# A change to a kernel

A Trainium2 kernel in Tile for eight cores. Each change is traced through the code before it is run; then its result is given, and at the end why.

## The inputs

From the reference program:

~~~python
D_MODEL = 1024
BATCH = 1
SEQ = 256
DEPTH = 2
D_MIX = D_MODEL
D_A = D_MIX // 4
H_A = 4
HD_A = D_A // H_A
CHUNK = 128
D_B = D_MIX // 2
H_B = 4
DH_B = D_B // (2 * H_B)
D_C = D_MIX // 4
G_C = 4
GD_C = D_C // G_C
POOL_WINDOWS = (2, 4, 8, 16)
D_IN = 2 * D_A + 3 * D_B + D_C
Q_BLOCK = 128
NUM_BUCKETS = 32
MAX_EXACT = NUM_BUCKETS // 2
MAX_DISTANCE = 128
D_FF = 2816
N_EXPERTS = 8
TOP_K = 2
D_FF_EXPERT = 3584
N_DENSE = (DEPTH + 1) // 2
N_MOE = DEPTH // 2
ALPHA = (2 * DEPTH) ** 0.25
BETA = (8 * DEPTH) ** -0.25
EPS = 1e-5
kernel_name = "hybrid_gmlp_diffattn_pool_moe_deepnorm"
F32 = jnp.float32
_drawn_inputs = setup_float32
def setup_float32(seed: int = 0) -> dict:
    key = jax.random.key(0)
    ks = jax.random.split(key, 24)
    nrm = lambda k, shape, sc: jax.random.normal(k, shape, F32) * sc
    return {
        "x": nrm(ks[0], (BATCH, SEQ, D_MODEL), 1.0),
        "w_in": nrm(ks[1], (DEPTH, D_MODEL, D_IN), D_MODEL ** -0.5),
        "w_out": nrm(ks[2], (DEPTH, D_MIX, D_MODEL), BETA * D_MIX ** -0.5),
        "gmlp_ws": nrm(ks[3], (DEPTH, H_A, CHUNK, CHUNK), CHUNK ** -0.5),
        "gmlp_bs": 1.0 + nrm(ks[4], (DEPTH, H_A, CHUNK), 0.02),
        "lam_q1": nrm(ks[5], (DEPTH, DH_B), 0.1),
        "lam_k1": nrm(ks[6], (DEPTH, DH_B), 0.1),
        "lam_q2": nrm(ks[7], (DEPTH, DH_B), 0.1),
        "lam_k2": nrm(ks[8], (DEPTH, DH_B), 0.1),
        "diff_subln_g": 1.0 + nrm(ks[9], (DEPTH, 2 * DH_B), 0.02),
        "rel_bias": nrm(ks[10], (NUM_BUCKETS, H_B), 0.5),
        "pool_w": nrm(ks[11], (DEPTH, G_C, GD_C, GD_C), GD_C ** -0.5),
        "pool_scale": 1.0 + nrm(ks[12], (DEPTH, D_C), 0.1),
        "ln1_g": 1.0 + nrm(ks[13], (DEPTH, D_MODEL), 0.02),
        "ln1_b": nrm(ks[14], (DEPTH, D_MODEL), 0.02),
        "ln2_g": 1.0 + nrm(ks[15], (DEPTH, D_MODEL), 0.02),
        "ln2_b": nrm(ks[16], (DEPTH, D_MODEL), 0.02),
        "ffn_w1": nrm(ks[17], (N_DENSE, D_MODEL, D_FF), D_MODEL ** -0.5),
        "ffn_w3": nrm(ks[18], (N_DENSE, D_MODEL, D_FF), D_MODEL ** -0.5),
        "ffn_w2": nrm(ks[19], (N_DENSE, D_FF, D_MODEL), BETA * D_FF ** -0.5),
        "router_w": nrm(ks[20], (N_MOE, D_MODEL, N_EXPERTS), D_MODEL ** -0.5),
        "moe_w1": nrm(ks[21], (N_MOE, N_EXPERTS, D_MODEL, D_FF_EXPERT), D_MODEL ** -0.5),
        "moe_w3": nrm(ks[22], (N_MOE, N_EXPERTS, D_MODEL, D_FF_EXPERT), D_MODEL ** -0.5),
        "moe_w2": nrm(ks[23], (N_MOE, N_EXPERTS, D_FF_EXPERT, D_MODEL), BETA * D_FF_EXPERT ** -0.5),
    }
def setup_float32(seed=0):
    import zlib
    import numpy as np
    out = dict(_drawn_inputs(seed))
    spreads = {}
    factors = {'gmlp_bs': 26.165, 'lam_q1': 2.706, 'diff_subln_g': 7.128, 'pool_scale': 3.912}
    for name, (base, spread) in spreads.items():
        noise = np.random.default_rng([zlib.crc32(name.encode()), seed]).standard_normal(out[name].shape)
        drawn = base * np.exp(spread * noise) if base else spread * noise
        out[name] = __import__('jax').numpy.asarray(drawn.astype(out[name].dtype))
    for name, factor in factors.items():
        out[name] = (out[name] * factor).astype(out[name].dtype)
    return out
def setup_inputs():
    return {k: jnp.asarray(v).astype(jnp.bfloat16) for k, v in setup_float32(0).items()}
~~~

## The kernel

This version passes the check below. Parts that the changes do not touch are left out, as marked.

~~~python
import math
import numpy as np
import ml_dtypes
from concourse import mybir, bass
BF = mybir.dt.bfloat16
F32 = mybir.dt.float32
U32 = mybir.dt.uint32
I32 = mybir.dt.int32
ACT = mybir.ActivationFunctionType
ALU = mybir.AluOpType
AX = mybir.AxisListType
ALPHA = 4.0 ** 0.25
EPS = 1e-5
NEG = -1e30
ALL8 = ("core_a", "core_b", "hbm")
HEAD = ("core_a", "core_b")
GROUPS = [list(range(8))]
PUMP = ((2, 10, 2, 9), (2,))
def input_shard_spec():
    return {
        "gmlp_ws": (None, HEAD, None, None),
        "gmlp_bs": (None, HEAD, None),
# ... lines 23 to 32 left out
def _bucket(d):
    if d < 16:
        return d
    v = 16 + int(math.log(np.float32(d) / 16) / math.log(128 / 16) * 16)
    return min(v, 31)
def _tables():
    cst = np.zeros((128, 7, 128), np.float32)
    cst[:, 0] = np.eye(128)
    cst[:, 1] = np.eye(128)[::-1]
    cst[:, 2] = 1.0 / 1024
    cst[:, 3] = 1.0 / 128
    cst[:, 4] = np.triu(np.ones((128, 128)), 1)
    cst[:, 5] = 1.0
    cst[:8, 6, 0:8] = np.triu(np.ones((8, 8)), 1)
    cst[:8, 6, 8:16] = np.triu(np.ones((8, 8)), 0)
    oh = np.zeros((2, 33, 2, 256), np.float32)
    for c in range(2):
        for j in range(256):
            d = 127 - j
            oh[c, _bucket(d) if d >= 0 else 32, 0, j] = 1
            d = 255 - j
            oh[c, _bucket(d) if c == 1 else 32, 1, j] = 1
    pm = np.zeros((8, 128, 2, 128), np.float32)
    for pid in range(8):
        h, c = divmod(pid, 2)
# ... lines 58 to 69 left out
def kernel(tc, ins, outs):
    nc = tc.nc
    out = outs[0]
    V, S, T, G, Q = nc.vector, nc.scalar, nc.tensor, nc.gpsimd, nc.sync
# ... lines 74 to 82 left out
    with st:
        wp = st.enter_context(tc.sbuf_pool(name="wp", bufs=1))
        sp = st.enter_context(tc.sbuf_pool(name="sp", bufs=1))
        EW = 7168 + 4096
        mega = wp.tile([128, 8, EW], BF, name="mega")
        def carve(e, lo, n, pat, **kw):
            return mega[:, e, lo:lo + n].rearrange(pat, **kw)
        early = [0]
        def E(shape, dt=BF):
            n = int(np.prod(shape[1:])) * (2 if dt == F32 else 1)
            lo = early[0]
            early[0] = lo + (n + 15) // 16 * 16
            assert early[0] <= EW
            a = mega[0:shape[0], 7, lo:lo + n]
            if dt == F32:
                a = a.bitcast(F32)
            names = "bcdefg"[:len(shape) - 1]
            return a.rearrange(f"p ({' '.join(names)}) -> p {' '.join(names)}", **dict(zip(names, shape[1:]))) if len(shape) > 2 else a
# ... lines 101 to 104 left out
        wo1 = wp.tile([128, 2, 1024], BF, name="wo1")
        wo = [carve(6, 7680, 2048, "p (k n) -> p k n", k=2), wo1[:]]
        cst = wp.tile([128, 7, 128], BF, name="cst")
        S.dma_start(out=cst[:], in_=cst_d[:, :, :])
        ident, anti, o1024, o128, tri, ones, tri8 = (cst[:, i, :] for i in range(7))
        rel = wp.tile([33, 1], BF, name="rel")
        V.memset(rel[32:33, :], NEG)
        S.dma_start(out=rel[0:32, :], in_=ins["rel_bias"][:, :])
        oh = E([33, 512], BF)
        S.dma_start(out=oh[:], in_=oh_d[bass.ds(cc_, 1), :, :, :].rearrange("o p a b -> (o p) (a b)"))
# ... lines 115 to 118 left out
        GRP = ((0, 128, 512), (128, 128, 1024), (448, 64, 256), (384, 64, 0), (256, 128, 1536), (512, 64, 2048))
        def load_wi(l, lo, hi):
            src = ins["w_in"][l, :, :].rearrange("(k p) n -> p k n", p=128)
            return [Q.dma_start(out=wi[l][:, :, off:off + n], in_=src[:, :, bass.ds(hh * n + base, n)]) for off, n, base in GRP[lo:hi]]
# ... lines 123 to 127 left out
        S.dma_start(out=lnrow[64:66, :], in_=ins["diff_subln_g"][:, :])
# ... lines 129 to 132 left out
        S.dma_start(out=wsn[:], in_=ins["gmlp_ws"][:, 0, :, :].rearrange("l t s -> t l s"))
        bsr = E([1, 2, 128], BF)
        G.dma_start(out=bsr[:], in_=ins["gmlp_bs"][:, :, :].rearrange("l o t -> o l t"))
        pm = E([128, 2, 128], BF)
        G.dma_start(out=pm[:], in_=pm_d[bass.ds(pid, 1), :, :, :].rearrange("o p a b -> (o p) a b"))
        pw = E([64, 2, 64], BF)
        G.dma_start(out=pw[:], in_=ins["pool_w"][:, 0, :, :].rearrange("l c d -> c l d"))
        psr = wp.tile([128, 2], BF, name="psr")
        G.dma_start(out=psr[64:128, :], in_=ins["pool_scale"][:, :].rearrange("l d -> d l"))
        def load_wo(l):
            w = ins["w_out"][l, :, :]
            held.append(Q.dma_start(out=wo[l][0:64, 0, :], in_=w[bass.ds(hh * 64, 64), :]))
            held.append(Q.dma_start(out=wo[l][64:128, 0, :], in_=w[bass.ds(hh * 64 + 768, 64), :]))
            held.append(Q.dma_start(out=wo[l][:, 1, :], in_=w[bass.ds(hh * 128 + 256, 128), :]))
# ... lines 147 to 150 left out
        held.append(Q.dma_start(out=f1, in_=ins["ffn_w1"][0, :, :].rearrange("(k p) n -> p k n", p=128)))
        held.append(Q.dma_start(out=f3, in_=ins["ffn_w3"][0, :, :].rearrange("(k p) n -> p k n", p=128)))
        held.append(Q.dma_start(out=f2[:, 0:2, :], in_=ins["ffn_w2"][0, 0:256, :].rearrange("(k p) n -> p k n", p=128)))
        held.append(Q.dma_start(out=f2[0:96, 2, :], in_=ins["ffn_w2"][0, 256:352, :]))
        rw = wp.tile([128, 8, 8], BF, name="rw")
        S.dma_start(out=rw[:], in_=ins["router_w"][0, :, :].rearrange("(k p) n -> p k n", p=128))
# ... lines 157 to 159 left out
        def pump(n, after=None):
            for i in range(min(n, len(pending))):
                d = pending.pop(0)()
                if after is not None and i < 3:
                    tc.add_manual_dep(d.ins, after.ins.name, dinfo, reason="pace")
                if len(issued) >= 3:
                    tc.add_manual_dep(d.ins, issued[-3].ins.name, dinfo, reason="pace")
                issued.append(d)
        def later(out, in_):
            pending.append(lambda: Q.dma_start(out=out, in_=in_))
        def load_moe(e):
            w13 = carve(e, 0, 7168, "p (k j n) -> p k j n", k=8, j=2)
            w2 = mega[0:112, e, 7168:EW].rearrange("p (k n) -> p k n", k=4)
            for j, n in enumerate(("moe_w1", "moe_w3")):
                src = ins[n][0, e, :, :].rearrange("(k p) n -> p k n", p=128)
                for k in range(0, 8, 4):
                    later(w13[:, k:k + 4, j, :], src[:, k:k + 4, :])
            src = ins["moe_w2"][0, e, :, :].rearrange("(k p) n -> p k n", p=112)
            for k in range(0, 4, 2):
                later(w2[:, k:k + 2, :], src[:, k:k + 2, :])
        src = ins["w_in"][1, :, :].rearrange("(k p) n -> p k n", p=128)
        for off, n, base in GRP:
            later(wi[1][:, :, off:off + n], src[:, :, bass.ds(hh * n + base, n)])
        src = ins["w_out"][1, :, :]
        later(wo[1][0:64, 0, :], src[bass.ds(hh * 64, 64), :])
        later(wo[1][64:128, 0, :], src[bass.ds(hh * 64 + 768, 64), :])
        later(wo[1][:, 1, :], src[bass.ds(hh * 128 + 256, 128), :])
        for e in range(8):
            load_moe(e)
        ps1 = ExitStack()
        pp = ps1.enter_context(tc.psum_pool(name="pp", bufs=2))
        def P(shape, dt=F32, tag="a"):
            return pp.tile(shape, dt, name=f"ps_{tag}", tag=tag)
# ... lines 193 to 196 left out
        xT = sp.tile([128, 8, 256], BF, name="xT", tag="xT")
# ... lines 198 to 203 left out
        resid = sp.tile([128, 8, 2, 16], F32, name="resid0", tag="xf")
# ... lines 205 to 207 left out
        S.copy(out=resid[:], in_=ptc[:])
# ... lines 209 to 211 left out
        V.tensor_copy(out=bvec[:], in_=pb[:])
# ... lines 213 to 216 left out
        for h in held:
            tc.add_manual_dep(h.ins, d.ins.name, mybir.DependencyInfo(mybir.DependencyClass.NoSync, mybir.DependencyReason.DATA), reason="bias first")
        epst = wp.tile([128, 1], F32, name="epst")
        V.memset(epst[:], EPS)
        def rsqrt(o, i):
            a = S.activation(o, i, ACT.Sqrt, bias=epst[0:o.shape[0]])
            V.reciprocal(o, o)
            return a
        junk = wp.tile([1, 8], F32, name="junk")
        def warm(f, x):
            S.activation(junk[0:1, 0:1], x, f, bias=epst[0:1], scale=0.0)
        lprod = E([1, 2, 128], F32)
        V.tensor_tensor(lprod[:], lamt[:, 0::2, :], lamt[:, 1::2, :], ALU.mult)
        lsum = wp.tile([1, 4], F32, name="lsum")
        V.tensor_reduce(out=lsum[:], in_=lprod[:].rearrange("o a (l d) -> o (a l) d", l=2), axis=AX.X, op=ALU.add)
        lexp = wp.tile([1, 4], F32, name="lexp")
        S.activation(lexp[:], lsum[:], ACT.Exp)
        lneg = wp.tile([1, 2], F32, name="lneg")
        warm(ACT.Gelu, lexp[0:1, 0:1])
        V.tensor_tensor(lneg[:], lexp[:, 2:4], lexp[:, 0:2], ALU.subtract)
        LI = [0.8 - 0.6 * math.exp(-0.3 * l) for l in range(2)]
# ... lines 238 to 241 left out
        nlam = wp.tile([128, 2], F32, name="nlam")
        V.tensor_copy(out=nlam[:], in_=plam[:])
        pln = P([128, 66], BF, "t")
        T.transpose(pln[:], lnrow[:], ident[0:66, 0:66])
        prm = wp.tile([128, 66], F32, name="prm")
        V.tensor_copy(out=prm[:], in_=pln[:])
        gq = wp.tile([128, 2], F32, name="gq")
# ... lines 249 to 251 left out
        psc = wp.tile([128, 2], F32, name="psc")
        V.tensor_copy(out=psc[64:128, :], in_=psr[64:128, :])
# ... lines 254 to 257 left out
        V.tensor_copy(out=wsT[:], in_=pws[:])
        for l in range(2):
            G.affine_select(out=wsT[:, l, :], in_=wsT[:, l, :], pattern=[[1, 128]], compare_op=ALU.is_ge, fill=0.0, base=0, channel_multiplier=-1)
        def allgather(src, dst, pat):
            with tc.collective(replica_groups=GROUPS, shared_outs=[dst], sems=1) as cc:
                inc = cc.remote_dma_broadcast_einops(dst, src, remote_sem=cc.sems[0], repeat=pat)
                cc.wait_inc(cc.sems[0], inc, acquire=[dst])
        def alltoall(src, dst, pat):
            with tc.collective(replica_groups=GROUPS, shared_outs=[dst], sems=1) as cc:
                inc = cc.remote_dma_broadcast_einops(dst, src, remote_sem=cc.sems[0], rearrange=pat)
                cc.wait_inc(cc.sems[0], inc, acquire=[dst])
        qz = []
        for l in range(2):
            z = E([128, 2, 128])
            G.memset(z[:], 0.0)
            qz.append(z)
        def silu(t, a):
            S.activation(t, a, ACT.Silu)
        mark = early[0]
        def mixer(l, xT, res):
            w = wi[l]
            early[0] = mark
            def projT(off, n, ntok, tag):
                p = P([n, ntok], F32, tag)
                for k in range(8):
                    T.matmul(p[:], lhsT=w[:, k, off:off + n], rhs=xT[:, k, 0:ntok], start=(k == 0), stop=(k == 7))
                return p
# ... lines 285 to 346 left out
            tc.add_manual_dep(rsqrt(mv[:, 1:2], mv[:, 1:2]).ins, ex.ins.name, mybir.DependencyInfo(mybir.DependencyClass.NoSync, mybir.DependencyReason.DATA), reason="one table load")
# ... lines 348 to 361 left out
            fo = sp.tile([128, 8, 8, 16], BF, name=f"fm{l}", tag="fo")
# ... lines 363 to 369 left out
            rc = sp.tile([128, 8, 8, 16], BF, name=f"rm{l}", tag="rc")
# ... lines 371 to 376 left out
        def lnorm(h, res, which, l):
# ... lines 378 to 388 left out
            m2 = sp.tile([128, 32], F32, name="m2", tag="m2")
            S.activation(m2[:], pst[:, 0, :], ACT.Square)
            rstd = sp.tile([128, 32], F32, name="rstd", tag="rstd")
# ... lines 392 to 402 left out
            xn = sp.tile([128, 8, 32], BF, name="xn", tag="xn")
            V.tensor_tensor(xn[:], t[:], b, ALU.add)
            xf = sp.tile([128, 8, 2, 16], F32, name="xf", tag="xf")
            G.tensor_tensor(xf[:].rearrange("p k c t -> p k (c t)"), t[:], b, ALU.add)
            return xn, xf
        def gather(xn, n):
            xA = sp.tile([128, 8, 8, 32], BF, name="xA" + n, tag="xA")
            allgather(xn[:].rearrange("p k t -> p (k t)"), xA[:].rearrange("p r k t -> p r (k t)"), "R p f -> S p R f")
            return xA
        def reduce_partials(fo):
            rc = sp.tile([128, 8, 256], BF, name="fr", tag="rc")
            alltoall(fo[:].rearrange("p s k t -> p s (k t)"), rc[:], "R p S t -> S p R t")
            pr = P([128, 8, 2, 16], F32, "a")
            for k in range(8):
                mm = T.matmul(pr[:].rearrange("p k c t -> p (k c t)"), lhsT=ident, rhs=rc[:, k, :], start=(k == 0), stop=(k == 7))
            pump(PUMP[0][2], mm)
            return pr
        xn, res = mixer(0, xT, resid)
        x1 = gather(xn, "a")
        hT = sp.tile([128, 3, 256], BF, name="hT", tag="hT")
        for f in range(3):
# ... lines 424 to 430 left out
            th = sp.tile([128, 256], F32, name="th", tag="th")
# ... lines 432 to 434 left out
        fo = sp.tile([128, 8, 8, 32], BF, name="fo", tag="fo")
# ... lines 436 to 446 left out
        xT1 = sp.tile([128, 8, 256], BF, name="xT1", tag="xT")
        x25 = x2[:].rearrange("p r k (c t) -> p k r c t", c=2)
        cp = V.tensor_copy(out=xT1[:, :, 0:128].rearrange("p k (r t) -> p k r t", r=8), in_=x25[:, :, :, bass.ds(cc_, 1), :].rearrange("p k r o t -> p k r (o t)"))
        S.copy(out=xT1[:, :, 128:256].rearrange("p k (r t) -> p k r t", r=8), in_=x25[:, :, :, bass.ds(1 - cc_, 1), :].rearrange("p k r o t -> p k r (o t)"))
        pump(PUMP[0][3], cp)
        xn, res = mixer(1, xT1, res)
        xg = gather(xn, "c")
        x3 = sp.tile([128, 8, 256], BF, name="x3", tag="xT")
        cp = V.tensor_copy(out=x3[:, 0:5, :].rearrange("p k (r t) -> p k r t", r=8), in_=xg[:, :, 0:5, :].rearrange("p r k t -> p k r t"))
        S.copy(out=x3[:, 5:8, :].rearrange("p k (r t) -> p k r t", r=8), in_=xg[:, :, 5:8, :].rearrange("p r k t -> p k r t"))
        pump(99, cp)
        iot = wp.tile([128, 128], F32, name="iot")
        G.iota(iot[:], pattern=[[1, 128]], base=0, channel_multiplier=0, allow_small_or_imprecise_dtypes=True)
# ... lines 460 to 463 left out
        lg = sp.tile([128, 2, 8], F32, name="lg")
        V.tensor_copy(out=lg[:], in_=plg[:])
        xn3 = sp.tile([128, 2, 8, 128], BF, name="xn3", tag="rc")
# ... lines 467 to 472 left out
        m8 = sp.tile([128, 2, 8], F32, name="m8")
        ix = sp.tile([128, 2, 8], U32, name="ix")
        for b in range(2):
            V.max(m8[:, b, :], lg[:, b, :])
            V.max_index(ix[:, b, :], m8[:, b, :], lg[:, b, :])
        ixf = sp.tile([128, 2, 2], F32, name="ixf")
        V.tensor_copy(out=ixf[:], in_=ix[:, :, 0:2])
        i8 = iot[:, 0:8].rearrange("p (o n) -> p o n", o=1).to_broadcast([128, 2, 8])
        e12 = sp.tile([128, 2, 2, 8], F32, name="e12")
        for j in range(2):
            V.tensor_tensor(e12[:, j, :, :], i8, ixf[:, :, j:j + 1].to_broadcast([128, 2, 8]), ALU.is_equal)
        sel = sp.tile([128, 2, 8], BF, name="sel")
        V.tensor_tensor(sel[:], e12[:, 0, :, :], e12[:, 1, :, :], ALU.add)
        ppos = P([128, 2, 8], F32, "a")
        T.matmul(ppos[:, 0, :], lhsT=tri, rhs=sel[:, 0, :], start=True, stop=True)
        T.matmul(ppos[:, 1, :], lhsT=ones, rhs=sel[:, 0, :], start=True, stop=False)
        T.matmul(ppos[:, 1, :], lhsT=tri, rhs=sel[:, 1, :], start=False, stop=True)
        pos = sp.tile([128, 2, 8], F32, name="pos")
        V.tensor_scalar(pos[:], sel[:], -1000.0, 1000.0, ALU.mult, ALU.add)
        V.tensor_tensor(pos[:], pos[:], ppos[:], ALU.add)
        OH = sp.tile([128, 2, 2, 8, 64], BF, name="OH", tag="fo")
        i64 = iot[:, 0:64].rearrange("p (o n) -> p o n", o=1).to_broadcast([128, 8, 64])
        for b in range(2):
            V.tensor_tensor(OH[:, 0, b, :, :], i64, pos[:, b, :].rearrange("p (e o) -> p e o", o=1).to_broadcast([128, 8, 64]), ALU.is_equal)
        dd = sp.tile([128, 2, 1], F32, name="dd")
        V.tensor_tensor(dd[:], m8[:, :, 1:2], m8[:, :, 0:1], ALU.subtract)
        S.activation(dd[:], dd[:], ACT.Exp)
        warm(ACT.Silu, dd[0:1, 0:1, 0])
        gg = sp.tile([128, 2, 2], F32, name="gg")
        V.tensor_scalar(gg[:, :, 0:1], dd[:], 1.0, None, ALU.add)
        V.reciprocal(gg[:, :, 0:1], gg[:, :, 0:1])
        V.tensor_tensor(gg[:, :, 1:2], dd[:], gg[:, :, 0:1], ALU.mult)
        gat = sp.tile([128, 2, 8], F32, name="gat")
        g2 = sp.tile([128, 2, 8], F32, name="g2t")
        G.tensor_tensor(gat[:], e12[:, 0, :, :], gg[:, :, 0:1].to_broadcast([128, 2, 8]), ALU.mult)
        G.tensor_tensor(g2[:], e12[:, 1, :, :], gg[:, :, 1:2].to_broadcast([128, 2, 8]), ALU.mult)
        G.tensor_tensor(gat[:], gat[:], g2[:], ALU.add)
        for b in range(2):
            G.tensor_tensor(OH[:, 1, b, :, :], OH[:, 0, b, :, :], gat[:, b, :].rearrange("p (e o) -> p e o", o=1).to_broadcast([128, 8, 64]), ALU.mult)
        pct = P([8, 1], F32, "a")
        for b in range(2):
            T.matmul(pct[:], lhsT=sel[:, b, :], rhs=ones[:, 0:1], start=(b == 0), stop=(b == 1))
        ov = sp.tile([8, 2], F32, name="ov")
        V.tensor_scalar(ov[:, 0:1], pct[:], 64.5, None, ALU.is_ge)
        V.tensor_scalar(ov[:, 1:2], pct[:], 192.5, None, ALU.is_ge)
        ovr = sp.tile([8, 128], BF, name="ovr")
        V.tensor_tensor(ovr[:], ov[:, 0:1].to_broadcast([8, 128]), ov[:, 1:2].to_broadcast([8, 128]), ALU.add)
        pO = P([128, 16], F32, "a")
        T.matmul(pO[:], lhsT=ovr[:], rhs=tri8[0:8, 0:16], start=True, stop=True)
        off = sp.tile([128, 16], F32, name="off")
        V.tensor_copy(out=off[:], in_=pO[:])
        eb = sp.tile([1, 8, 8], F32, name="eb")
        V.tensor_tensor(eb[:], off[0:1, 8:16].rearrange("p (o n) -> p o n", o=1).to_broadcast([1, 8, 8]), iot[0:1, 0:8].rearrange("p (n o) -> p n o", o=1).to_broadcast([1, 8, 8]), ALU.is_le)
        ebs = sp.tile([1, 8], F32, name="ebs")
        V.tensor_reduce(out=ebs[:], in_=eb[:], axis=AX.X, op=ALU.add)
        V.tensor_scalar(ebs[:], ebs[:], 7.0, None, ALU.min)
        ebi = sp.tile([1, 9], I32, name="ebi")
        V.tensor_copy(out=ebi[:, 0:8], in_=ebs[:])
        V.tensor_copy(out=ebi[:, 8:9], in_=off[0:1, 15:16])
        val = sp.tile([128, 2, 8], F32, name="val")
        V.tensor_scalar(val[:], pos[:], 64.0, -4096.0, ALU.is_lt, ALU.mult)
        V.tensor_tensor(val[:], val[:], pos[:], ALU.add)
        V.tensor_scalar(off[:, 0:8], off[:, 0:8], 128.0, -64.0, ALU.mult, ALU.add)
        V.tensor_tensor(val[:], val[:], off[:, 0:8].rearrange("p (o n) -> p o n", o=1).to_broadcast([128, 2, 8]), ALU.add)
        idx = sp.tile([128, 2, 2], F32, name="idx")
        for j in range(2):
            V.tensor_tensor(e12[:, j, :, :], e12[:, j, :, :], val[:], ALU.mult)
        V.tensor_reduce(out=idx[:], in_=e12[:], axis=AX.X, op=ALU.add)
        ps1.close()
        NS = 3
        NO = 7
        ereg = [nc.values_load(ebi[:, j:j + 1], engines=[mybir.EngineType.PE], min_val=0, max_val=7, skip_runtime_bounds_check_because="clamped to 0..7 above") for j in range(NO)]
        nov = nc.values_load(ebi[:, 8:9], min_val=0, max_val=7, skip_runtime_bounds_check_because="512 assignments fill at most 7 overflow blocks")
        with tc.psum_pool(name="pacc", bufs=1) as pacc, tc.psum_pool(name="pab", bufs=1) as pabp, tc.psum_pool(name="pt", bufs=2) as ptp:
            acc = [pacc.tile([128, 2, 256], F32, name=f"acc{j}") for j in range(4)]
            xgb = sp.tile([128, 2, 8, 128], BF, name="xgb", tag="xA")
            mbuf = sp.tile([128, 2048], BF, name="mbuf", tag="xT")
            gtb = sp.tile([128, 3, 256], BF, name="gtb")
            turn = [0]
            def slots(j):
                oo = mbuf[:, 1536:2048].rearrange("p (i b s) -> p i b s", i=2, b=2)
                o2 = mbuf[:, 1024:1280].rearrange("p (b s) -> p b s", b=2)
                for b in range(2):
                    V.tensor_scalar(oo[:, 1, b, :], iot[:], idx[:, 0, b:b + 1], -128.0 * j, ALU.subtract, ALU.is_equal)
                    V.tensor_scalar(o2[:, b, :], iot[:], idx[:, 1, b:b + 1], -128.0 * j, ALU.subtract, ALU.is_equal)
                V.tensor_tensor(oo[:, 0, :, :], oo[:, 1, :, :], o2[:], ALU.add)
                for b in range(2):
                    V.tensor_scalar(o2[:, b, :], o2[:, b, :], gg[:, b, 1:2], None, ALU.mult)
                    V.scalar_tensor_tensor(oo[:, 1, b, :], oo[:, 1, b, :], gg[:, b, 0:1], o2[:, b, :], ALU.mult, ALU.add)
                return [oo[:, 0, b, :] for b in range(2)], [oo[:, 1, b, :] for b in range(2)]
            def fetch(oh, ohg):
                xg = xgb[:, turn[0] % 2, :, :]
                for half in range(2):
                    pt = ptp.tile([128, 4, 128], F32, name="pg", tag="t")
                    for kk in range(4):
                        for b in range(2):
                            T.matmul(pt[:, kk, :], lhsT=xn3[:, b, half * 4 + kk, :], rhs=oh[b], start=(b == 0), stop=(b == 1))
                    (S.copy if half else V.tensor_copy)(out=xg[:, half * 4:half * 4 + 4, :], in_=pt[:])
                gt = gtb[:, turn[0] % 3, :]
                turn[0] += 1
                pt = ptp.tile([128, 2, 128], BF, name="pgt", tag="t")
                for b in range(2):
                    T.transpose(pt[:, b, :], ohg[b], ident)
                V.tensor_copy(out=gt, in_=pt[:].rearrange("p b t -> p (b t)"))
                return xg, gt
            def up(xg, ws):
                pa = pabp.tile([128, 2, 512], F32, name="pa", tag="pa")
                for k in range(8):
                    for j in range(2):
                        for w, s0, n in ws:
                            T.matmul(pa[s0:s0 + n, j, 0:448], lhsT=xg[:, k, s0:s0 + n], rhs=w(k, j), start=(k == 0), stop=(k == 7), skip_group_check=True)
                th = sp.tile([128, 448], F32, name="th2", tag="th")
                silu(th[:], pa[:, 0, 0:448])
                h = sp.tile([128, 448], BF, name="h", tag="h")
                V.tensor_tensor(h[:], th[:], pa[:, 1, 0:448], ALU.mult)
                return h
            def flip(h):
                pt = ptp.tile([112, 4, 128], BF, name="pht", tag="t")
                for f in range(4):
                    T.transpose(pt[:, f, :], h[:, f * 112:f * 112 + 112], ident)
                ht = sp.tile([112, 4, 128], BF, name="ht", tag="hT")
                S.copy(out=ht[:], in_=pt[:])
                return ht
            def down(ht, ws):
                y = mbuf[:, 0:1024]
                for half in range(2):
                    py = ptp.tile([128, 512], F32, name="py", tag="t")
                    for f in range(4):
                        for w, s0, n in ws:
                            T.matmul(py[s0:s0 + n, :], lhsT=ht[:, f, s0:s0 + n], rhs=w(f, half), start=(f == 0), stop=(f == 3), skip_group_check=True)
                    (V.tensor_copy if half else S.copy)(out=y[:, half * 512:half * 512 + 512], in_=py[:])
                return y
            def combine(y, gt, first=False, last=False):
                for j in range(8):
                    T.matmul(acc[j // 2][:, j % 2, :], lhsT=y[:, j * 128:j * 128 + 128], rhs=gt, start=(first and j % 2 == 0), stop=(last and j % 2 == 1), skip_group_check=True)
            def stat_up(p):
                return [((lambda k, j, e=2 * p + i: mega[:, e, k * 896 + j * 448:k * 896 + j * 448 + 448]), 64 * i, 64) for i in range(2)]
            def stat_dn(p):
                return [((lambda f, half, e=2 * p + i: mega[0:112, e, 7168 + f * 1024 + half * 512:7168 + f * 1024 + half * 512 + 512]), 64 * i, 64) for i in range(2)]
            def ov_up(j):
                return [((lambda k, jj: mega[:, bass.ds(ereg[j], 1), k * 896 + jj * 448:k * 896 + jj * 448 + 448].rearrange("p o n -> p (o n)")), 0, 128)]
            def ov_dn(j):
                return [((lambda f, half: mega[0:112, bass.ds(ereg[j], 1), 7168 + f * 1024 + half * 512:7168 + f * 1024 + half * 512 + 512].rearrange("p o n -> p (o n)")), 0, 128)]
            items = []
            for p in range(4):
                items.append((lambda p=p: ([OH[:, 0, b, 2 * p:2 * p + 2, :].rearrange("p e s -> p (e s)") for b in range(2)], [OH[:, 1, b, 2 * p:2 * p + 2, :].rearrange("p e s -> p (e s)") for b in range(2)]), stat_up(p), stat_dn(p)))
            for j in range(NS):
                items.append((lambda j=j: slots(j), ov_up(j), ov_dn(j)))
            prev = None
            with tc.manual_schedule(engines={mybir.EngineType.PE}):
                cur = fetch(*items[0][0]())
                for i, (oh, wu, wd) in enumerate(items):
                    h = up(cur[0], wu)
                    gt = cur[1]
                    if i + 1 < len(items):
                        cur = fetch(*items[i + 1][0]())
                    if prev is not None:
                        y = down(prev[0], prev[2])
                    ht = flip(h)
                    if prev is not None:
                        combine(y, prev[1], first=(i == 1))
                    prev = (ht, gt, wd)
                combine(down(prev[0], prev[2]), prev[1])
            def rest(j):
                with tc.If(nov > j, preferred_fallthrough_block=False):
                    xg, gt = fetch(*slots(j))
                    combine(down(flip(up(xg, ov_up(j))), ov_dn(j)), gt)
                    if j + 1 < NO:
                        rest(j + 1)
            rest(NS)
            warm(ACT.Sqrt, acc[0][0:1, 0, 0:1])
            fo = sp.tile([128, 8, 8, 32], BF, name="fo2", tag="fo")
            for j in range(4):
                (V.tensor_copy if j % 2 else S.copy)(out=fo[:, :, j * 2:j * 2 + 2, :], in_=acc[j][:].rearrange("p k (s t) -> p s k t", s=8))
        ps2 = ExitStack()
        pp = ps2.enter_context(tc.psum_pool(name="pp2", bufs=2))
        pr = reduce_partials(fo)
        xn, _ = lnorm(pr[:], res, 2, 1)
        pt = P([32, 8, 128], BF, "t")
        for k in range(8):
            T.transpose(pt[:, k, :], xn[:, k, :], ident)
        xo = sp.tile([32, 1024], BF, name="xo", tag="rc")
        S.copy(out=xo[:], in_=pt[:].rearrange("p k n -> p (k n)"))
# ... lines 656 to 661 left out
~~~

## The check

Each version is built for the chip and then run in the instruction-level simulator with its race detector on. The run must end, and the outputs must be finite and agree with the reference within bounds. A version can fail by a data race, a semaphore race, a deadlock, NaN or inf, wrong values, a read of memory that it has not written, or a refusal by the build. The simulator fills memory that was never written with NaN and refuses most reads of bytes that still belong to an earlier tile. Tile gives a tile its slot at its first write; tiles of one tag take their slots in the order in which the code first writes them, while other ready work may be reordered; a deadlock over slots is found when the kernel is built.

## Change 1, to the kernel above

~~~diff
--- before.py
+++ after.py
@@ -44,7 +44,7 @@
     cst[:, 4] = np.triu(np.ones((128, 128)), 1)
     cst[:, 5] = 1.0
     cst[:8, 6, 0:8] = np.triu(np.ones((8, 8)), 1)
-    cst[:8, 6, 8:16] = np.triu(np.ones((8, 8)), 0)
+    cst[:8, 6, 8:16] = np.eye(8)
     oh = np.zeros((2, 33, 2, 256), np.float32)
     for c in range(2):
         for j in range(256):
@@ -169,14 +169,15 @@
             pending.append(lambda: Q.dma_start(out=out, in_=in_))
         def load_moe(e):
             w13 = carve(e, 0, 7168, "p (k j n) -> p k j n", k=8, j=2)
-            w2 = mega[0:112, e, 7168:EW].rearrange("p (k n) -> p k n", k=4)
             for j, n in enumerate(("moe_w1", "moe_w3")):
                 src = ins[n][0, e, :, :].rearrange("(k p) n -> p k n", p=128)
                 for k in range(0, 8, 4):
                     later(w13[:, k:k + 4, j, :], src[:, k:k + 4, :])
-            src = ins["moe_w2"][0, e, :, :].rearrange("(k p) n -> p k n", p=112)
-            for k in range(0, 4, 2):
-                later(w2[:, k:k + 2, :], src[:, k:k + 2, :])
+            w2 = mega[:, e, 7168:EW].rearrange("p (k n) -> p k n", k=4)
+            later(w2[64:128, 0, :], ins["moe_w2"][0, e, 0:64, :])
+            src = ins["moe_w2"][0, e, 64:448, :].rearrange("(k p) n -> p k n", p=128)
+            later(w2[:, 1:3, :], src[:, 0:2, :])
+            later(w2[:, 3, :], src[:, 2, :])
         src = ins["w_in"][1, :, :].rearrange("(k p) n -> p k n", p=128)
         for off, n, base in GRP:
             later(wi[1][:, :, off:off + n], src[:, :, bass.ds(hh * n + base, n)])
@@ -454,9 +455,9 @@
         x3 = sp.tile([128, 8, 256], BF, name="x3", tag="xT")
         cp = V.tensor_copy(out=x3[:, 0:5, :].rearrange("p k (r t) -> p k r t", r=8), in_=xg[:, :, 0:5, :].rearrange("p r k t -> p k r t"))
         S.copy(out=x3[:, 5:8, :].rearrange("p k (r t) -> p k r t", r=8), in_=xg[:, :, 5:8, :].rearrange("p r k t -> p k r t"))
+        for e in range(8):
+            G.memset(mega[0:64, e, 7168:8192], 0.0)
         pump(99, cp)
-        iot = wp.tile([128, 128], F32, name="iot")
-        G.iota(iot[:], pattern=[[1, 128]], base=0, channel_multiplier=0, allow_small_or_imprecise_dtypes=True)
         plg = P([128, 2, 8], F32, "a")
         for b in range(2):
             for k in range(8):
@@ -477,7 +478,9 @@
             V.max_index(ix[:, b, :], m8[:, b, :], lg[:, b, :])
         ixf = sp.tile([128, 2, 2], F32, name="ixf")
         V.tensor_copy(out=ixf[:], in_=ix[:, :, 0:2])
-        i8 = iot[:, 0:8].rearrange("p (o n) -> p o n", o=1).to_broadcast([128, 2, 8])
+        io256 = wp.tile([128, 256], BF, name="io256")
+        G.iota(io256[:], pattern=[[1, 256]], base=0, channel_multiplier=0, allow_small_or_imprecise_dtypes=True)
+        i8 = io256[:, 0:8].rearrange("p (o n) -> p o n", o=1).to_broadcast([128, 2, 8])
         e12 = sp.tile([128, 2, 2, 8], F32, name="e12")
         for j in range(2):
             V.tensor_tensor(e12[:, j, :, :], i8, ixf[:, :, j:j + 1].to_broadcast([128, 2, 8]), ALU.is_equal)
@@ -490,157 +493,129 @@
         pos = sp.tile([128, 2, 8], F32, name="pos")
         V.tensor_scalar(pos[:], sel[:], -1000.0, 1000.0, ALU.mult, ALU.add)
         V.tensor_tensor(pos[:], pos[:], ppos[:], ALU.add)
-        OH = sp.tile([128, 2, 2, 8, 64], BF, name="OH", tag="fo")
-        i64 = iot[:, 0:64].rearrange("p (o n) -> p o n", o=1).to_broadcast([128, 8, 64])
+        pct = P([8, 1], F32, "a")
         for b in range(2):
-            V.tensor_tensor(OH[:, 0, b, :, :], i64, pos[:, b, :].rearrange("p (e o) -> p e o", o=1).to_broadcast([128, 8, 64]), ALU.is_equal)
+            T.matmul(pct[:], lhsT=sel[:, b, :], rhs=ones[:, 0:1], start=(b == 0), stop=(b == 1))
+        ctr = sp.tile([8, 128], BF, name="ctr")
+        V.tensor_copy(out=ctr[:], in_=pct[:].to_broadcast([8, 128]))
+        pO = P([128, 16], F32, "a")
+        T.matmul(pO[:], lhsT=ctr[:], rhs=tri8[0:8, 0:16], start=True, stop=True)
+        ebi = sp.tile([1, 16], I32, name="ebi")
+        V.tensor_copy(out=ebi[:, 0:8], in_=pO[0:1, 0:8])
+        V.tensor_scalar(ebi[:, 8:16], pO[0:1, 8:16], 1.0, None, ALU.max)
+        off = sp.tile([128, 8], F32, name="off")
+        V.tensor_copy(out=off[:], in_=pO[:, 0:8])
         dd = sp.tile([128, 2, 1], F32, name="dd")
         V.tensor_tensor(dd[:], m8[:, :, 1:2], m8[:, :, 0:1], ALU.subtract)
         S.activation(dd[:], dd[:], ACT.Exp)
         warm(ACT.Silu, dd[0:1, 0:1, 0])
         gg = sp.tile([128, 2, 2], F32, name="gg")
-        V.tensor_scalar(gg[:, :, 0:1], dd[:], 1.0, None, ALU.add)
+        G.tensor_scalar(gg[:, :, 0:1], dd[:], 1.0, None, ALU.add)
         V.reciprocal(gg[:, :, 0:1], gg[:, :, 0:1])
-        V.tensor_tensor(gg[:, :, 1:2], dd[:], gg[:, :, 0:1], ALU.mult)
-        gat = sp.tile([128, 2, 8], F32, name="gat")
-        g2 = sp.tile([128, 2, 8], F32, name="g2t")
-        G.tensor_tensor(gat[:], e12[:, 0, :, :], gg[:, :, 0:1].to_broadcast([128, 2, 8]), ALU.mult)
-        G.tensor_tensor(g2[:], e12[:, 1, :, :], gg[:, :, 1:2].to_broadcast([128, 2, 8]), ALU.mult)
-        G.tensor_tensor(gat[:], gat[:], g2[:], ALU.add)
-        for b in range(2):
-            G.tensor_tensor(OH[:, 1, b, :, :], OH[:, 0, b, :, :], gat[:, b, :].rearrange("p (e o) -> p e o", o=1).to_broadcast([128, 8, 64]), ALU.mult)
-        pct = P([8, 1], F32, "a")
-        for b in range(2):
-            T.matmul(pct[:], lhsT=sel[:, b, :], rhs=ones[:, 0:1], start=(b == 0), stop=(b == 1))
-        ov = sp.tile([8, 2], F32, name="ov")
-        V.tensor_scalar(ov[:, 0:1], pct[:], 64.5, None, ALU.is_ge)
-        V.tensor_scalar(ov[:, 1:2], pct[:], 192.5, None, ALU.is_ge)
-        ovr = sp.tile([8, 128], BF, name="ovr")
-        V.tensor_tensor(ovr[:], ov[:, 0:1].to_broadcast([8, 128]), ov[:, 1:2].to_broadcast([8, 128]), ALU.add)
-        pO = P([128, 16], F32, "a")
-        T.matmul(pO[:], lhsT=ovr[:], rhs=tri8[0:8, 0:16], start=True, stop=True)
-        off = sp.tile([128, 16], F32, name="off")
-        V.tensor_copy(out=off[:], in_=pO[:])
-        eb = sp.tile([1, 8, 8], F32, name="eb")
-        V.tensor_tensor(eb[:], off[0:1, 8:16].rearrange("p (o n) -> p o n", o=1).to_broadcast([1, 8, 8]), iot[0:1, 0:8].rearrange("p (n o) -> p n o", o=1).to_broadcast([1, 8, 8]), ALU.is_le)
-        ebs = sp.tile([1, 8], F32, name="ebs")
-        V.tensor_reduce(out=ebs[:], in_=eb[:], axis=AX.X, op=ALU.add)
-        V.tensor_scalar(ebs[:], ebs[:], 7.0, None, ALU.min)
-        ebi = sp.tile([1, 9], I32, name="ebi")
-        V.tensor_copy(out=ebi[:, 0:8], in_=ebs[:])
-        V.tensor_copy(out=ebi[:, 8:9], in_=off[0:1, 15:16])
+        G.tensor_tensor(gg[:, :, 1:2], dd[:], gg[:, :, 0:1], ALU.mult)
         val = sp.tile([128, 2, 8], F32, name="val")
-        V.tensor_scalar(val[:], pos[:], 64.0, -4096.0, ALU.is_lt, ALU.mult)
-        V.tensor_tensor(val[:], val[:], pos[:], ALU.add)
-        V.tensor_scalar(off[:, 0:8], off[:, 0:8], 128.0, -64.0, ALU.mult, ALU.add)
-        V.tensor_tensor(val[:], val[:], off[:, 0:8].rearrange("p (o n) -> p o n", o=1).to_broadcast([128, 2, 8]), ALU.add)
+        G.tensor_tensor(val[:], pos[:], off[:].rearrange("p (o n) -> p o n", o=1).to_broadcast([128, 2, 8]), ALU.add)
         idx = sp.tile([128, 2, 2], F32, name="idx")
         for j in range(2):
-            V.tensor_tensor(e12[:, j, :, :], e12[:, j, :, :], val[:], ALU.mult)
+            G.tensor_tensor(e12[:, j, :, :], e12[:, j, :, :], val[:], ALU.mult)
         V.tensor_reduce(out=idx[:], in_=e12[:], axis=AX.X, op=ALU.add)
+        PEe, ACe, DVe = mybir.EngineType.PE, mybir.EngineType.Activation, mybir.EngineType.DVE
+        why = "counts of 256 tokens and their exclusive sums"
+        _, cnt = nc.values_load_multi_w_load_instructions(ebi[:, 8:16], engines=[PEe, ACe, DVe], min_val=1, max_val=256, skip_runtime_bounds_check_because=why)
+        _, ofs = nc.values_load_multi_w_load_instructions(ebi[:, 0:8], engines=[ACe, DVe], min_val=0, max_val=512, skip_runtime_bounds_check_because=why)
         ps1.close()
-        NS = 3
-        NO = 7
-        ereg = [nc.values_load(ebi[:, j:j + 1], engines=[mybir.EngineType.PE], min_val=0, max_val=7, skip_runtime_bounds_check_because="clamped to 0..7 above") for j in range(NO)]
-        nov = nc.values_load(ebi[:, 8:9], min_val=0, max_val=7, skip_runtime_bounds_check_because="512 assignments fill at most 7 overflow blocks")
-        with tc.psum_pool(name="pacc", bufs=1) as pacc, tc.psum_pool(name="pab", bufs=1) as pabp, tc.psum_pool(name="pt", bufs=2) as ptp:
+        def shapes(eng, base, lst):
+            regs = [eng.shape_register(base + i) for i in range(len(lst))]
+            eng.move_shape(regs, lst)
+            return regs
+        sPE, sA, sV = [], [], []
+        for e in range(8):
+            sPE.append(shapes(T, e, [[(1, cnt[e])]])[0])
+            sA.append(shapes(S, 2 * e, [[(1, cnt[e]), (256, 2)], [(1, cnt[e])]]))
+            sV.append(shapes(V, e, [[(1, cnt[e]), (256, 2)]]))
+        yT = mega[:, 0, 0:6144].rearrange("p (d s) -> p d s", d=8)
+        ohg = mega[:, 0, 6144:7168].rearrange("p (b s) -> p b s", b=2)
+        gtb = mega[:, 1, 0:1024].rearrange("p (q t) -> p q t", q=4)
+        yN = mega[:, 1, 1024:3072].rearrange("p (i n) -> p i n", i=2)
+        o2 = mega[:, 1, 3072:4096].rearrange("p (b s) -> p b s", b=2)
+        xgb = [sp.tile([128, 8, 256], BF, name=f"xg{i}", tag=t) for i, t in enumerate(("xT", "xA"))]
+        hb = sp.tile([128, 2, 4, 256], BF, name="hb", tag="fo")
+        V.memset(hb[0:64, :, 0, :], 0.0)
+        with tc.psum_pool(name="pu", bufs=3) as pup, tc.psum_pool(name="pg", bufs=2) as pgp, tc.psum_pool(name="pd", bufs=3) as pdp:
+            def fetch(e):
+                oh = sp.tile([128, 2, 256], BF, name="ohe", tag="ohe", bufs=2)
+                for b in range(2):
+                    V.tensor_scalar(oh[:, b, :], io256[:], pos[:, b, e:e + 1], None, ALU.is_equal)
+                xg = xgb[e % 2]
+                for q in range(4):
+                    pt = pgp.tile([128, 2, 256], F32, name="pgx", tag="g")
+                    for kk in range(2):
+                        for b in range(2):
+                            T.matmul(pt[:, kk, :].shape_from_register(sPE[e]), lhsT=xn3[:, b, 2 * q + kk, :], rhs=oh[:, b, :].shape_from_register(sPE[e]), start=(b == 0), stop=(b == 1))
+                    if q % 2:
+                        S.activation(xg[:, 2 * q:2 * q + 2, :].shape_from_register(sA[e][0]), pt[:].shape_from_register(sA[e][0]), ACT.Copy)
+                    else:
+                        V.tensor_copy(out=xg[:, 2 * q:2 * q + 2, :].shape_from_register(sV[e][0]), in_=pt[:].shape_from_register(sV[e][0]))
+            def up(e):
+                x = xgb[e % 2]
+                th = sp.tile([128, 4, 256], BF, name="th2", tag="hT")
+                for g in range(4):
+                    pa = pup.tile([128, 2, 256], F32, name="pa", tag="u")
+                    for c in (2 * g, 2 * g + 1)[:2 if g < 3 else 1]:
+                        for k in range(8):
+                            lo = k * 896 + c * 128
+                            T.matmul(pa[:, c % 2, :].shape_from_register(sPE[e]), lhsT=mega[:, e, lo:lo + 128], rhs=x[:, k, :].shape_from_register(sPE[e]), start=(k == 0), stop=(k == 7))
+                    for c in (2 * g, 2 * g + 1)[:2 if g < 3 else 1]:
+                        for half in range(2 if c < 3 else (1 if c == 3 else 0)):
+                            S.activation(th[64 - 64 * half:128 - 64 * half, c + half, :].shape_from_register(sA[e][1]), pa[64 * half:64 * half + 64, c % 2, :].shape_from_register(sA[e][1]), ACT.Silu)
+                        lo = 64 if c == 3 else 0
+                        if c >= 3:
+                            V.tensor_tensor(hb[lo:128, e % 2, c - 3, :], th[lo:128, c - 3, :], pa[lo:128, c % 2, :], ALU.mult)
+            def down(e):
+                for q in range(4):
+                    py = pdp.tile([128, 2, 256], F32, name="py", tag="d")
+                    for i in range(2):
+                        for f in range(4):
+                            lo = 7168 + f * 1024 + (2 * q + i) * 128
+                            T.matmul(py[:, i, :].shape_from_register(sPE[e]), lhsT=mega[:, e, lo:lo + 128], rhs=hb[:, e % 2, f, :].shape_from_register(sPE[e]), start=(f == 0), stop=(f == 3))
+                    dst = yT[:, 2 * q:2 * q + 2, bass.ds(ofs[e], 256)]
+                    if q % 2:
+                        S.copy(out=dst, in_=py[:])
+                    else:
+                        V.tensor_copy(out=dst, in_=py[:])
+            with tc.manual_schedule(engines={PEe}):
+                fetch(0)
+                for e in range(8):
+                    up(e)
+                    if e < 7:
+                        fetch(e + 1)
+                    down(e)
+            warm(ACT.Sqrt, hb[0:1, 0, 0, 0:1])
+            io = io256[:, 0:128]
+            for b in range(2):
+                for q in range(4):
+                    sl = slice(q * 128, q * 128 + 128)
+                    V.tensor_scalar(ohg[:, b, sl], io, idx[:, 0, b:b + 1], -128.0 * q, ALU.subtract, ALU.is_equal)
+                    V.tensor_scalar(o2[:, b, sl], io, idx[:, 1, b:b + 1], -128.0 * q, ALU.subtract, ALU.is_equal)
+                V.tensor_scalar(o2[:, b, :], o2[:, b, :], gg[:, b, 1:2], None, ALU.mult)
+                V.scalar_tensor_tensor(ohg[:, b, :], ohg[:, b, :], gg[:, b, 0:1], o2[:, b, :], ALU.mult, ALU.add)
+            for q2 in range(2):
+                pt = pgp.tile([128, 2, 2, 128], BF, name="pgt", tag="g")
+                for qq in range(2):
+                    for b in range(2):
+                        T.transpose(pt[:, qq, b, :], ohg[:, b, (2 * q2 + qq) * 128:(2 * q2 + qq + 1) * 128], ident)
+                V.tensor_copy(out=gtb[:, 2 * q2:2 * q2 + 2, :], in_=pt[:].rearrange("p q b t -> p q (b t)"))
+        with tc.psum_pool(name="pacc", bufs=1) as pacc, tc.psum_pool(name="ptr", bufs=2) as ptr:
             acc = [pacc.tile([128, 2, 256], F32, name=f"acc{j}") for j in range(4)]
-            xgb = sp.tile([128, 2, 8, 128], BF, name="xgb", tag="xA")
-            mbuf = sp.tile([128, 2048], BF, name="mbuf", tag="xT")
-            gtb = sp.tile([128, 3, 256], BF, name="gtb")
-            turn = [0]
-            def slots(j):
-                oo = mbuf[:, 1536:2048].rearrange("p (i b s) -> p i b s", i=2, b=2)
-                o2 = mbuf[:, 1024:1280].rearrange("p (b s) -> p b s", b=2)
-                for b in range(2):
-                    V.tensor_scalar(oo[:, 1, b, :], iot[:], idx[:, 0, b:b + 1], -128.0 * j, ALU.subtract, ALU.is_equal)
-                    V.tensor_scalar(o2[:, b, :], iot[:], idx[:, 1, b:b + 1], -128.0 * j, ALU.subtract, ALU.is_equal)
-                V.tensor_tensor(oo[:, 0, :, :], oo[:, 1, :, :], o2[:], ALU.add)
-                for b in range(2):
-                    V.tensor_scalar(o2[:, b, :], o2[:, b, :], gg[:, b, 1:2], None, ALU.mult)
-                    V.scalar_tensor_tensor(oo[:, 1, b, :], oo[:, 1, b, :], gg[:, b, 0:1], o2[:, b, :], ALU.mult, ALU.add)
-                return [oo[:, 0, b, :] for b in range(2)], [oo[:, 1, b, :] for b in range(2)]
-            def fetch(oh, ohg):
-                xg = xgb[:, turn[0] % 2, :, :]
-                for half in range(2):
-                    pt = ptp.tile([128, 4, 128], F32, name="pg", tag="t")
-                    for kk in range(4):
-                        for b in range(2):
-                            T.matmul(pt[:, kk, :], lhsT=xn3[:, b, half * 4 + kk, :], rhs=oh[b], start=(b == 0), stop=(b == 1))
-                    (S.copy if half else V.tensor_copy)(out=xg[:, half * 4:half * 4 + 4, :], in_=pt[:])
-                gt = gtb[:, turn[0] % 3, :]
-                turn[0] += 1
-                pt = ptp.tile([128, 2, 128], BF, name="pgt", tag="t")
-                for b in range(2):
-                    T.transpose(pt[:, b, :], ohg[b], ident)
-                V.tensor_copy(out=gt, in_=pt[:].rearrange("p b t -> p (b t)"))
-                return xg, gt
-            def up(xg, ws):
-                pa = pabp.tile([128, 2, 512], F32, name="pa", tag="pa")
-                for k in range(8):
-                    for j in range(2):
-                        for w, s0, n in ws:
-                            T.matmul(pa[s0:s0 + n, j, 0:448], lhsT=xg[:, k, s0:s0 + n], rhs=w(k, j), start=(k == 0), stop=(k == 7), skip_group_check=True)
-                th = sp.tile([128, 448], F32, name="th2", tag="th")
-                silu(th[:], pa[:, 0, 0:448])
-                h = sp.tile([128, 448], BF, name="h", tag="h")
-                V.tensor_tensor(h[:], th[:], pa[:, 1, 0:448], ALU.mult)
-                return h
-            def flip(h):
-                pt = ptp.tile([112, 4, 128], BF, name="pht", tag="t")
-                for f in range(4):
-                    T.transpose(pt[:, f, :], h[:, f * 112:f * 112 + 112], ident)
-                ht = sp.tile([112, 4, 128], BF, name="ht", tag="hT")
-                S.copy(out=ht[:], in_=pt[:])
-                return ht
-            def down(ht, ws):
-                y = mbuf[:, 0:1024]
-                for half in range(2):
-                    py = ptp.tile([128, 512], F32, name="py", tag="t")
-                    for f in range(4):
-                        for w, s0, n in ws:
-                            T.matmul(py[s0:s0 + n, :], lhsT=ht[:, f, s0:s0 + n], rhs=w(f, half), start=(f == 0), stop=(f == 3), skip_group_check=True)
-                    (V.tensor_copy if half else S.copy)(out=y[:, half * 512:half * 512 + 512], in_=py[:])
-                return y
-            def combine(y, gt, first=False, last=False):
+            for q in range(4):
+                pt = ptr.tile([128, 8, 128], BF, name="pyt", tag="t")
+                for d in range(8):
+                    T.transpose(pt[:, d, :], yT[:, d, q * 128:q * 128 + 128], ident)
+                y = yN[:, q % 2, :]
+                S.copy(out=y[:, 0:512], in_=pt[:, 0:4, :].rearrange("p d n -> p (d n)"))
+                V.tensor_copy(out=y[:, 512:1024], in_=pt[:, 4:8, :].rearrange("p d n -> p (d n)"))
                 for j in range(8):
-                    T.matmul(acc[j // 2][:, j % 2, :], lhsT=y[:, j * 128:j * 128 + 128], rhs=gt, start=(first and j % 2 == 0), stop=(last and j % 2 == 1), skip_group_check=True)
-            def stat_up(p):
-                return [((lambda k, j, e=2 * p + i: mega[:, e, k * 896 + j * 448:k * 896 + j * 448 + 448]), 64 * i, 64) for i in range(2)]
-            def stat_dn(p):
-                return [((lambda f, half, e=2 * p + i: mega[0:112, e, 7168 + f * 1024 + half * 512:7168 + f * 1024 + half * 512 + 512]), 64 * i, 64) for i in range(2)]
-            def ov_up(j):
-                return [((lambda k, jj: mega[:, bass.ds(ereg[j], 1), k * 896 + jj * 448:k * 896 + jj * 448 + 448].rearrange("p o n -> p (o n)")), 0, 128)]
-            def ov_dn(j):
-                return [((lambda f, half: mega[0:112, bass.ds(ereg[j], 1), 7168 + f * 1024 + half * 512:7168 + f * 1024 + half * 512 + 512].rearrange("p o n -> p (o n)")), 0, 128)]
-            items = []
-            for p in range(4):
-                items.append((lambda p=p: ([OH[:, 0, b, 2 * p:2 * p + 2, :].rearrange("p e s -> p (e s)") for b in range(2)], [OH[:, 1, b, 2 * p:2 * p + 2, :].rearrange("p e s -> p (e s)") for b in range(2)]), stat_up(p), stat_dn(p)))
-            for j in range(NS):
-                items.append((lambda j=j: slots(j), ov_up(j), ov_dn(j)))
-            prev = None
-            with tc.manual_schedule(engines={mybir.EngineType.PE}):
-                cur = fetch(*items[0][0]())
-                for i, (oh, wu, wd) in enumerate(items):
-                    h = up(cur[0], wu)
-                    gt = cur[1]
-                    if i + 1 < len(items):
-                        cur = fetch(*items[i + 1][0]())
-                    if prev is not None:
-                        y = down(prev[0], prev[2])
-                    ht = flip(h)
-                    if prev is not None:
-                        combine(y, prev[1], first=(i == 1))
-                    prev = (ht, gt, wd)
-                combine(down(prev[0], prev[2]), prev[1])
-            def rest(j):
-                with tc.If(nov > j, preferred_fallthrough_block=False):
-                    xg, gt = fetch(*slots(j))
-                    combine(down(flip(up(xg, ov_up(j))), ov_dn(j)), gt)
-                    if j + 1 < NO:
-                        rest(j + 1)
-            rest(NS)
-            warm(ACT.Sqrt, acc[0][0:1, 0, 0:1])
+                    T.matmul(acc[j // 2][:, j % 2, :], lhsT=y[:, j * 128:j * 128 + 128], rhs=gtb[:, q, :], start=(q == 0 and j % 2 == 0), stop=(q == 3 and j % 2 == 1), skip_group_check=True)
             fo = sp.tile([128, 8, 8, 32], BF, name="fo2", tag="fo")
             for j in range(4):
                 (V.tensor_copy if j % 2 else S.copy)(out=fo[:, :, j * 2:j * 2 + 2, :], in_=acc[j][:].rearrange("p k (s t) -> p s k t", s=8))
~~~

### Trace

1. The hunks, in order.
 - `_tables`: `cst[:8, 6, 8:16]` becomes an identity, so tri8 columns 8:16 pass counts through.
 - `load_moe`: w2 is split as 64 rows in partitions 64:128 of chunk 0, then three 128-row chunks, giving seven DMAs per expert instead of six.
 - After x3: Pool memsets `mega[0:64, e, 7168:8192]`. `iot` goes, and `io256` (BF, 256 wide) arrives.
 - Routing: OH, gat and the overflow blocks go. `ctr`, `pO`, `ebi` (16 wide), `off`, and Pool forms of gg, val and e12 come in.
 - Register loads cnt and ofs, and shape registers on PE, ACT and DVE.
 - Expert loop: pools pu(3), pg(2), pd(3); tiles xg0/xg1 (tags xT, xA), hb (fo), th2 (hT), ohe; yT, ohg, gtb, yN and o2 inside mega experts 0 and 1.
 - Final combine: pacc and ptr.

2. Are the counts and offsets exact? `ctr` holds counts up to 256, and every integer up to 256 is exact in bf16. With ctr as lhsT and tri8 as rhs, columns 0:8 give exclusive sums and columns 8:16 the counts themselves. `ebi[:, 8:16]` is clamped to at least 1. The eight counts sum to 512 before the clamp, so ofs lies in 0..512. The declared bounds hold.

3. Do the one-hots select the right tokens? A selected token has pos = 0 + its rank, at most 255; an unselected one has at least 1000. io256 carries 0..255 exactly in bf16. In the combine, `io - idx == -128q` means io = idx - 128q, and idx = rank + offset lies in 0..511. Four q values cover 512 slots. This closes.

4. Does the w1/w3 split line up with w2? The 896 columns are w1 in 0:448 and w3 in 448:896.
 - c=0: half 0 goes to th[64:128, 0] as units 0..63, half 1 to th[0:64, 1] as units 64..127.
 - c=1: units 128..191 go to th[64:128, 1].
 - c=3: half 0 holds units 384..447, to th[64:128, 3]; partitions 64:128 of PSUM hold w3 units 0..63, multiplied with th[64:128, 0].
 - c=4: w3 units 64..191 meet th[:, 1].
 - c=6: units 320..447 meet th[:, 3].
 The w2 rows match: 0..63 in the upper half of chunk 0, then 64, 192 and 320 onward. The zero halves are written by `V.memset(hb[0:64, :, 0, :], 0.0)` and the Pool memsets.

5. Can the slower pump list overwrite live data in mega? The list still starts with nine layer-1 loads, and later experts are reached no earlier because each now has seven pieces. The memset comes after mixer 1 and the gather, and the printed scratch users precede it. Some carve users are left out and are not judged.

6. PSUM space and groups. [128,2,256] F32 is 2048 B, one bank; 3+2+3 = 8 banks after `ps1.close()`. Then 4 acc + 2 ptr ([128,8,128] BF, 2048 B) = 6. In fetch, the second half's start clears the bank's bits after the first half's group has ended; the Trainium skill's PSUM page says only bits are cleared, not data. In the final combine `start=(q == 0 and j % 2 == 0)` clears once per bank, so the second half overwrites on clear bits. Closed.

7. Does yT overlay live weights? yT takes mega expert 0 bytes of w1/w3, first written in down(0), after up(0) in program order; Tile tracks that WAR. w2 at 7168 is untouched. The dynamic write ends at 512+256 = 768, which is 6144/8. gtb, yN and o2 sit in expert 1's w1/w3, written after the loop. Closed.

8. Which columns does each instruction of up(e) write? Matmul outputs are `pa[:, c % 2, :].shape_from_register(sPE[e])`, with shape `[(1, cnt[e])]`, so columns 0..cnt-1. The Silu writes `th[...].shape_from_register(sA[e][1])`, the same cnt columns. Then
 `V.tensor_tensor(hb[lo:128, e % 2, c - 3, :], th[lo:128, c - 3, :], pa[lo:128, c % 2, :], ALU.mult)`
 carries no shape: 256 columns. Who writes th and pa in columns cnt..255? For cnt = 64 as an example, columns 64..255 of th2's first allocation were written by nobody under that name. Tag hT previously held the dense FFN tile of 1536 B; th chunk 0 occupies bytes 0..1023 of that slot, so columns 64..255 hold the earlier tile's bytes. Chunks from byte 1536 on have no writer known from the printed lines. pa likewise lies in PSUM last held by pool pp or never written. No memset of th or pa exists.

9. Could cnt be 256 and hide this? Counts sum to 512 over eight experts, so at most two experts can have 256, and the others read past their cnt. th2 is a fresh tile each expert, and pa a fresh one each group.

10. Does the garbage matter to values? down(e) reads hb through sPE[e], only cnt columns, so garbage there goes nowhere. But down repeats the pattern: py is written for cnt columns and `S.copy(out=dst, in_=py[:])` or V.tensor_copy reads all 256. The tail lands at ofs+cnt.., overwritten by the next expert, and the last tail lies at 512 and above, which no transpose reads. So on the chip the result would be right; the check, however, refuses such reads or meets NaN in them.

11. Remaining places. Fetch's evacuations use sA/sV on both sides, so xg reads stay within cnt. Pool's new operands are all SBUF. Tensor_tensor has one PSUM input. ACT moving partitions 0:64 to 64:128 starts on quadrant boundaries. hb is 4096 B, equal to the fo slot; th2 grows hT to 4096 B while several tiles go, and the full total cannot be formed. The limit on shape registers is not stated by the Trainium skill.

12. Weighing: routing, layout, banks and overlays hold. The full-width reads of th, pa and py beyond cnt occur on every schedule; the first is the c=3 tensor_tensor of the first expert with fewer than 256 tokens. A stale or unwritten read is forecast, with NaN along the way as the neighbouring form. The remaining doubt is whether the simulator credits a register-shaped write with its static width.

Verdict before the run: it reads memory that it has not written, or goes out of bounds (chance of passing: 24 in 100).

### Result

The version read memory that it had not written, or went out of bounds.

~~~text
concourse.bass_interp.WorkerFailure: Worker process crashed during simulation: 1 (exit code 1), 2 (exit code 1), 3 (exit code 1), 4 (exit code 1), 5 (exit code 1), 6 (exit code 1), 7 (exit code 1), 8 (exit code 1)
Worker 1 raised RuntimeError: Attempt to read data for sbuf tensor th2_1150 (id: 70) accessed memory that's potentially conflicting with
- hT_424 (line 423, id: 30)
(The other workers' errors are in this exception's `raised`, and on stderr.)
~~~

## Trying a fix

Step 8 found this: th2_1150 is the first expert's th and hT_424 the dense FFN's hT in tag hT; columns from cnt up are read unwritten. pa and py share the slip. A full-width write of th, pa and py must precede the register-shaped writes.

~~~diff
--- before.py
+++ after.py
@@ -560,6 +560,8 @@
                 x = xgb[e % 2]
                 th = sp.tile([128, 4, 256], BF, name="th2", tag="hT")
+                V.memset(th[:], 0.0)
                 for g in range(4):
                     pa = pup.tile([128, 2, 256], F32, name="pa", tag="u")
+                    V.memset(pa[:], 0.0)
                     for c in (2 * g, 2 * g + 1)[:2 if g < 3 else 1]:
                         for k in range(8):
@@ -575,4 +577,5 @@
                 for q in range(4):
                     py = pdp.tile([128, 2, 256], F32, name="py", tag="d")
+                    V.memset(py[:], 0.0)
                     for i in range(2):
                         for f in range(4):
~~~

Each tile now owns all its bytes before the Silu or a matmul writes cnt columns, so the dense reads meet zeros at worst. The groups still begin with start=True, which overwrites those zeros. No space is added. The memsets become the first writes of tags hT, u and d, each waiting only on earlier uses. The remaining risk is a later fault that the refusal hid, in the register-shaped accesses or the dynamic copies into yT. Chance of passing: 68 in 100.

The patched version passed the check.

The run confirms that the full-width memsets remove the refusal and that the check finds no second fault behind it; the patched version was not run on a chip. The zeros reach only columns that no useful result depends on, so the patch makes the reads defined and leaves the values that count as they were. The patch cures the fault, and no run tested the memsets of pa and py alone. "must precede" is too strong for th and pa: shaping the multiply's operands by the count would also avoid the tail. Given up: nine DVE memsets an expert stand before its writes.

## Why change 1 failed

The rule is the check's own: it refuses most reads of bytes that still belong to an earlier tile, or that were never written. Before the change, `silu(th[:], pa[:, 0, 0:448])` wrote all of th and the matmuls wrote `pa[..., 0:448]`, so the multiply read only written bytes.

The chip would not be harmed: `down` passes hb through `sPE[e]`, so the garbage products in columns cnt..255 never enter a matmul. A py tail lands from `ofs[e]` + cnt onward, where the next expert overwrites it, or at 512 and above, which the final transposes never read.

The trace in hindsight. Step 8 decided it, and step 10 rightly found the garbage unused. Step 12's doubt, whether a register-shaped write is credited with its static width, is settled for the Silu's write of th: the read was refused. Step 4's "c=4: w3 units 64..191 meet th[:, 1]" recounts right, since chunk 3 holds w3 units 0..63 in its upper half. Step 5 rested on left-out carve users. Step 7's closing of the overlays agrees with the patched version, which keeps them and passes. Step 10's py tail is covered there by a memset of each py. Two byte counts in the trace are false, though neither decided the verdict. A chunk of th is 256 BF columns, 512 bytes, so chunk 0 occupies bytes 0..511 of the slot and not step 8's 0..1023. The whole tile is 2048 bytes a partition, so th2 asks 2048 B of tag hT and not step 11's 4096 B.

To carry over. When writes to a tile are narrowed to a runtime count by a shape register, check that every reader of that tile is narrowed alike, or that the bytes it reads beyond the count were written under that name before the read.
